# A change to a kernel

A Trainium2 kernel in raw Bass. Each change is traced through the code before it is run; then its result is given, and at the end why.

## The inputs

From the reference program:

~~~python
D_MODEL = 1024
BATCH = 1
SEQ = 1024
DEPTH = 2
EPS = 1e-6
D_ATT = D_MODEL // 2
D_HY = D_MODEL - D_ATT
ATT_HEADS = 4
ATT_V_DIM = D_ATT // ATT_HEADS
ATT_QK_DIM = ATT_V_DIM // 2
ROPE_DIM = ATT_QK_DIM // 4
ROPE_THETA = 500000.0
Q_BLOCK = 128
HY_SHORT_CONV = 3
HY_EMB_BANDS = 16
HY_EMB_DIM = 1 + 2 * HY_EMB_BANDS
HY_FILTER_FF = 64
HY_TARGET = 1e-2
HY_FAST_DECAY = 0.3
HY_SLOW_DECAY = 1.5
HY_MIN_DECAY = math.log(HY_TARGET) / HY_SLOW_DECAY
HY_MAX_DECAY = math.log(HY_TARGET) / HY_FAST_DECAY
IN_EVEN = 3 * D_ATT + 3 * D_HY
ML_HEADS = 4
ML_V_DIM = D_MODEL // ML_HEADS
ML_QK_DIM = ML_V_DIM // 2
ML_CHUNK = 128
SHORT_CONV = 3
ML_QK_W = 2 * ML_HEADS * ML_QK_DIM
IN_ODD = ML_QK_W + 2 * D_MODEL + 4 * ML_HEADS
N_GROUPS = 4
EXPERTS_PER_GROUP = 8
N_EXPERTS = N_GROUPS * EXPERTS_PER_GROUP
TOP_K = 2
D_EXPERT = D_MODEL // 2
MOE_BLOCK = 128
N_EVEN = (DEPTH + 1) // 2
N_ODD = DEPTH // 2
kernel_name = 'hybrid_diffattn_hyena_mlstm_hmoe_encoder'
~~~

The reference program's inputs, by name, type and shape:

~~~text
x: float32 [1, 1024, 1024]
mix_norm: float32 [2, 1024]
ffn_norm: float32 [2, 1024]
ev_w_in: float32 [1, 1024, 3072]
ev_q_norm: float32 [1, 64]
ev_k_norm: float32 [1, 64]
ev_lam_q1: float32 [1, 64]
ev_lam_k1: float32 [1, 64]
ev_lam_q2: float32 [1, 64]
ev_lam_k2: float32 [1, 64]
ev_subln: float32 [1, 128]
ev_hy_conv_w: float32 [1, 3, 1536]
ev_hy_conv_b: float32 [1, 1536]
ev_hy_f_w1: float32 [1, 33, 64]
ev_hy_f_b1: float32 [1, 64]
ev_hy_f_freq: float32 [1, 64]
ev_hy_f_w2: float32 [1, 64, 64]
ev_hy_f_b2: float32 [1, 64]
ev_hy_f_w3: float32 [1, 64, 1024]
ev_hy_skip: float32 [1, 512]
ev_w_out: float32 [1, 1024, 1024]
od_w_in: float32 [1, 1024, 3088]
od_conv_w: float32 [1, 3, 1024]
od_conv_b: float32 [1, 1024]
od_gate_b: float32 [1, 16]
od_out_norm: float32 [1, 1024]
od_w_out: float32 [1, 1024, 1024]
moe_wg: float32 [2, 1024, 4]
moe_bg: float32 [2, 4]
moe_we: float32 [2, 1024, 32]
moe_be: float32 [2, 32]
moe_w1: float32 [2, 32, 1024, 512]
moe_w3: float32 [2, 32, 1024, 512]
moe_w2: float32 [2, 32, 512, 1024]
~~~

## The kernel

This version passes the check below. Parts that the changes do not touch are left out, as marked.

~~~python
from collections import namedtuple
from contextlib import ExitStack
import numpy as np
import concourse.bass as bass
from concourse import mybir
F32 = mybir.dt.float32
F32R = mybir.dt.float32r
I32 = mybir.dt.int32
ALU = mybir.AluOpType
ACT = mybir.ActivationFunctionType
AX = mybir.AxisListType.X
P = 128
D = 1024
T = 1024
NT = T // P
KD = D // P
HALF = 512
EPS = 1e-6
AH = 4
# ... lines 20 to 23 left out
HC = 512 // P
# ... lines 25 to 28 left out
CH = 256
MH = 4
# ... lines 31 to 35 left out
GATE_ROWS = 6
# ... lines 37 to 47 left out
S_ATT, S_HY, S_OUT0, S_MOE0 = 0, 3, 6, 8
# ... lines 49 to 59 left out
def build(nc, I, out):
    ctx = ExitStack()
    with ctx:
# ... lines 63 to 77 left out
        def take(n):
            assert n <= POOL, n
            return pool[:n]
# ... lines 81 to 90 left out
        def sb(stack, name, shape, dt=F32, side=None):
            return stack.enter_context(nc.sbuf_tensor(name, shape, dt, side=side))
        xs = nc.dram_tensor("x_scratch", (T, D), F32).ap()
# ... lines 94 to 96 left out
        def sb_pair(stack, name, shape):
            at = -(-nc.sbuf_base // 32) * 32
            t = sb(stack, name, shape)
            return t, nc.alloc_sbuf_tensor_at(name + "_rest", shape, F32R, offset=at)
# ... lines 101 to 103 left out
        ones = sb(ctx, "ones", [P, P])
# ... lines 105 to 108 left out
        psum = ctx.enter_context(nc.psum_tensor("psum", [P, 8, 512], F32))
        def half_chunk(w, c0):
            return w[:, c0:c0 + HALF].rearrange("(k p) c -> p k c", p=P)
        def chunk_src(n):
# ... lines 113 to 122 left out
            layer, m = (0, n - S_MOE0) if n < S_ML else (1, n - S_MOE1)
# ... lines 124 to 145 left out
        def chunk_wait(pe, n):
            pe.wait_ge(chunk_in[n % RING], 16 * (n // RING + 1))
        def wide(n):
            return ring[:, n % RING, :].rearrange("p (k c) -> p k c", k=8)
        def wide_rest(n):
            return ring_rest[:, n % RING, :].rearrange("p (k c) -> p k c", k=8)
        def rest_of(out, whole, high):
            return nc.vector.tensor_tensor(out, whole, high.bitcast(F32), ALU.subtract)
        def idle_products(bank, n):
            for _ in range(n):
                nc.tensor.transpose(psum[:, bank, 0:P], ident[:], ident[:])
# ... lines 157 to 161 left out
        def attention_project(q, kH, kL, v, src, gain):
# ... lines 163 to 166 left out
            with ExitStack() as st:
# ... lines 168 to 174 left out
                wH = sb(st, "w_high_qk", [P, 2, 8, HALF], F32R)
                xH = sb(st, "x_high_qk", [P, 2, KD, P], F32R)
                xL = sb(st, "x_rest_qk", [P, 2, KD, P], F32R)
                ss, ms, sd, rs = (sb(st, f"{n}_x", [P, NT]) for n in ("ss", "ms", "sd", "rs"))
# ... lines 179 to 185 left out
                with nc.Block(no_gpsimd_drain=True) as block:
# ... lines 187 to 259 left out
                    def _(act):
# ... lines 261 to 305 left out
                        for i in range(STEPS):
# ... lines 307 to 317 left out
                            nc.scalar.activation(stat[:, 1, i % 2, :], stat[:, 0, i % 2, :], ACT.Sqrt,
                                                 scale=(64.0 if i < NT else 1.0)).then_inc(root_ok, 1)
# ... lines 320 to 333 left out
                    def _(dve):
# ... lines 335 to 384 left out
                        def row_norm(j):
                            if j < NT:
                                dve.wait_ge(row_root, j + 1)
                                nc.vector.reciprocal(rs[:, j:j + 1], sd[:, j:j + 1]).then_inc(row_recip, 1)
# ... lines 389 to 404 left out
                        for i in range(STEPS):
# ... lines 406 to 410 left out
                            ).then_inc(summed, 1)
                            dve.wait_ge(summed, i + 1)
# ... lines 413 to 430 left out
        def attention(q, kH, kL, v, o):
            (scored, max_neg, expd, comb, turned_lo, turned_hi, wt_lo, wt_hi, summed, o_copied, lam_in, lam_ok,
             chain, q_high, q_rest) = take(15)
            with ExitStack() as st:
# ... lines 435 to 450 left out
                with nc.Block(no_gpsimd_drain=True) as block:
                    @block.sync
                    def _(sp):
                        for n, name in enumerate(("ev_lam_q1", "ev_lam_q2", "ev_lam_k1", "ev_lam_k2")):
                            sp.dma_start(lam[:, n, :], I[name].partition_broadcast(P)).then_inc(lam_in, 16)
                    @block.tensor
                    def _(pe):
# ... lines 458 to 485 left out
                        def values(i, half):
# ... lines 487 to 494 left out
                            if half:
                                last.then_inc(summed, 1)
# ... lines 497 to 558 left out
                    def _(act):
# ... lines 560 to 566 left out
                        def move(i, half):
                            act.wait_ge(turned_hi if half else turned_lo, i + 1)
                            if i >= 2:
                                act.wait_ge(summed, i - 1)
                            nc.scalar.copy(wT[:, i % 2, 4 * half:4 * half + 4, :].rearrange("p k t -> p (k t)"),
                                           psum[:, TB, :]).then_inc(wt_hi if half else wt_lo, 1)
                        def keep(i):
                            h, j = divmod(i, NT)
                            act.wait_ge(summed, i + 1)
                            nc.scalar.activation(o[:, j, h * DV:(h + 1) * DV], psum[:, OB, (i % 2) * DV:(i % 2 + 1) * DV],
                                                 ACT.Copy, scale=r[:, i, 0:1]).then_inc(o_copied, 1)
# ... lines 578 to 594 left out
        def marks_at(layer):
            at, gates_at = (0, 2) if layer else (6, 4)
            A = xnL[:, at:at + 2, :].rearrange("p c n -> p (c n)").rearrange("p (k j s) -> p k j s", k=2, j=NT)
# ... lines 598 to 604 stand in the diff
            x_in, x_out, xn_out, gate_in = pool[25:28], pool[28:31], pool[31:33], pool[33:35]
            (ready, shifted, expd, picked, placed, factors, marked, listed, slots_ok, met, blank) = pool[35:46]
            logit_read, places_read, totalled = pool[46:49]
            slots, slot_gate, xg, M, F, gH, gL, incl, cst, tok = (
                lists.slots, lists.slot_gate, lists.xg, lists.M, lists.F, lists.gH, lists.gL, lists.incl, lists.cst,
                lists.tok)
# ... lines 611 to 622 stand in the diff
                else:
                    xr, sq = t("x_res", [P, 3, D])[:], t("sq", [P, D])[:]
                    xt = t("x_turned", [P, 2, KD, P])[:]
# ... lines 626 to 645 left out
                both = t("both", [P, NT, NE], F32R)
# ... lines 647 to 649 left out
                A, B = marks_at(layer)
# ... lines 651 to 653 left out
                MAGIC = 1.5 * 2.0 ** 23
                rows = xsrc.rearrange("(j p) d -> p j d", p=P)
# ... lines 656 to 661 stand in the diff
                    return slice(4 * half, 4 * half + 4)
                def cols(c):
                    return slice(512 * c, 512 * c + 512)
                def part(n):
                    return slice(2 * (n % PARTS), 2 * (n % PARTS) + 2)
# ... lines 667 to 670 left out
                def y_source(j, half):
                    if hs is None:
                        return yT[:, quad(half), j * P:(j + 1) * P]
                    return bank4(turn_bank(j, half))
                with nc.Block(no_gpsimd_drain=True) as block:
                    @block.sync
                    def _(sp):
# ... lines 678 to 690 left out
                        if hs is not None:
                            sp.dma_start(h_bc[:], head_gain.partition_broadcast(P)).then_inc(head_in, 16)
# ... lines 693 to 702 left out
                        for j in range(NT):
                            load_gate(j + 4)
                            sp.wait_ge(added, 2 * j + 2)
# ... lines 706 to 732 left out
                    def _(pe):
                        def turn_y(j, half):
# ... lines 735 to 741 left out
                            for k in range(4):
                                at = (4 * half + k) * P
                                last = nc.tensor.transpose(psum[:, turn_bank(j, half), k * P:(k + 1) * P], hs[:, j, at:at + P], ident[:])
                            last.then_inc(turned, 1)
                        def project(j, c):
                            if j >= 2:
                                pe.wait_ge(added, 2 * j - 3 + c)
                            for k in range(KD):
                                if c == 1 and k == (2 if j == NT - 1 else 4) and j:
                                    if j == NT - 1:
                                        early_places(1)
                                    logits(j - 1, 0)
# ... lines 754 to 761 stand in the diff
                        def turn_x(j, half):
                            if j and half == 0:
                                pe.wait_ge(copied_lo, j)
                                pe.wait_ge(copied_hi, j)
                            pe.wait_ge(added, 2 * j + half + 1)
# ... lines 767 to 836 left out
                        pe.wait_ge(marked, 4)
                        list_slots(7, 8).then_inc(listed, 1)
                        for j in range(NT):
# ... lines 840 to 848 stand in the diff
                        def split_y(j, half):
                            if j >= NT:
                                return
                            if j >= 2 and half == 0:
                                act.wait_ge(proj, 2 * j - 2)
                            if hs is not None:
                                act.wait_ge(turned, 2 * j + half + 1)
                            nc.scalar.copy(yH[:, j % 2, quad(half), :], y_source(j, half)).then_inc(y_high, 1)
                        def h_squares(j):
                            if hs is None or j >= NT:
# ... lines 859 to 865 left out
                        def h_roots(j):
# ... lines 867 to 869 left out
                            nc.scalar.activation(h_sd[:, j, :], h_ms[:, j, :], ACT.Sqrt).then_inc(h_root, 1)
                        def move(j):
# ... lines 872 to 874 left out
                            nc.scalar.copy(xt[:, j % 2, 0:4, :], bank4(XT)).then_inc(copied_lo, 1)
                        if hs is None:
                            split_y(0, 0)
                            split_w(0)
                            split_w(1)
# ... lines 880 to 885 stand in the diff
                            h_roots(0)
                            split_w(1)
# ... lines 888 to 900 left out
                        nc.scalar.copy(upperR[:], upper[:]).then_inc(ready, 1)
                        nc.scalar.copy(onesR[:], ones[:]).then_inc(ready, 1)
                        for j in range(NT):
# ... lines 904 to 912 left out
                            act.wait_ge(added, 2 * j + 2)
                            if j:
                                act.wait_ge(squared, j)
                            nc.scalar.activation(sq, xr[:, j % 3, :], ACT.Square,
                                                 accum_out=ss[:, j:j + 1]).then_inc(squared, 1)
                            act.wait_ge(mean_ok, j + 1)
                            nc.scalar.activation(sd[:, j:j + 1], ms[:, j:j + 1], ACT.Sqrt).then_inc(root_ok, 1)
# ... lines 920 to 927 left out
                    def _(dve):
                        V = nc.vector
                        did = Tally(chain)
                        def step(ins):
# ... lines 932 to 938 stand in the diff
                            if j >= NT:
                                return
                            dve.wait_ge(y_high, 2 * j + half + 1)
                            rest_of(yL[:, j % 2, quad(half), :], y_source(j, half), yH[:, j % 2, quad(half), :]
                                    ).then_inc(y_rest, 1)
                        def h_means(j):
                            if hs is None or j >= NT:
# ... lines 946 to 970 left out
                        def add(j, c):
# ... lines 972 to 974 left out
                            V.tensor_tensor(xr[:, j % 3, cols(c)], xr[:, j % 3, cols(c)], psum[:, 2 * (j % 2) + c, :],
                                            ALU.add).then_inc(added, 1)
                        def scale_of(j):
                            one_ = slice(j, j + 1)
                            dve.wait_ge(squared, j + 1)
                            V.tensor_scalar(ms[:, one_], ss[:, one_], 1.0 / D, EPS, ALU.mult, ALU.add).then_inc(mean_ok, 1)
                            h_scale(j + 3)
                            dve.wait_ge(root_ok, j + 1)
                            V.reciprocal(rs[:, one_], sd[:, one_]).then_inc(recip_ok, 1)
# ... lines 984 to 1059 left out
                        def pick_experts(js):
# ... lines 1061 to 1066 left out
                            V.tensor_tensor(both[:, js, :], M[:, 0, js, :], M[:, 1, js, :], ALU.add).then_inc(picked, 1)
# ... lines 1068 to 1150 left out
        def hyena_project(z, yT, xnH, o, gain, post, hidden, consts):
# ... lines 1152 to 1154 left out
            with ExitStack() as st:
                sq = sb(st, "sq_att", [P, 2, AH * DV])
                ss, ms, sd, rs = (sb(st, f"{n}_att", [P, NT, AH]) for n in ("ss", "ms", "sd", "rs"))
# ... lines 1158 to 1162 left out
                wH = sb(st, "w_high_hy", [P, 2, KD, P], F32R)
# ... lines 1164 to 1185 left out
                with nc.Block(no_gpsimd_drain=True) as block:
# ... lines 1187 to 1236 left out
                    def _(act):
# ... lines 1238 to 1269 left out
                        for i in range(STEPS):
# ... lines 1271 to 1283 left out
                            if i == MLP - 2:
                                act.wait_ge(squared, NT)
                                act.dma_start(w3b, I["hy_w3"][1]).then_inc(back_in, 16)
# ... lines 1287 to 1289 left out
                    def _(dve):
# ... lines 1291 to 1305 left out
                        def both_directions():
                            dve.wait_ge(mlp_in, 16 * 7)
                            dve.wait_ge(back_in, 16)
                            for s, op in ((0, ALU.add), (1, ALU.subtract)):
                                rows = slice(s * FF, (s + 1) * FF)
                                nc.vector.tensor_tensor(w3[rows, :], w3[rows, :], w3b[rows, :], op).then_inc(summed, 1)
# ... lines 1312 to 1315 left out
                        def scale(j):
                            dve.wait_ge(root_ok, j + 1)
                            dve.wait_ge(chain, did(nc.vector.reciprocal(rs[:, j, :], sd[:, j, :])))
# ... lines 1319 to 1322 left out
                            ins.then_inc(scaled, 1)
                        def split_w(i):
                            if i < STEPS:
                                dve.wait_ge(w_high, i + 1)
                                rest_of(block_of(wide_rest, i), block_of(wide, i), wH[:, i % 2, :, :]
                                        ).then_inc(w_rest, 1)
                        split_w(0)
                        for n in range(4):
                            dve.wait_ge(x_high, n + 1)
                            rest_of(xnL[x_piece(n)], xnT[x_piece(n)], xnH[x_piece(n)]).then_inc(x_rest, 1)
# ... lines 1333 to 1372 left out
        def hyena_filter(z, zT, hidden, consts, hs, hd, hinv, tab):
# ... lines 1374 to 1377 left out
            with ExitStack() as st:
# ... lines 1379 to 1384 left out
                with nc.Block(no_gpsimd_drain=True) as block:
                    @block.sync
                    def _(sp):
                        for kt in range(FT):
                            sp.dma_start(tab[:, kt, :, :, :], I["c_dft"][kt]).then_inc(tab_in, 16)
# ... lines 1390 to 1423 left out
                    def _(act):
# ... lines 1425 to 1430 left out
                        for n in range(NT):
# ... lines 1432 to 1438 left out
                            if n == 0:
                                act.wait_ge(sized, 1)
                                nc.scalar.activation(total[0:1, :], hs[0:1, 0, :], ACT.Abs).then_inc(patched, 1)
                            if n % 2 == 0:
                                act.wait_ge(turned, n + 1)
                                nc.scalar.copy(zT[:, n, :], psum[:, 4, :]).then_inc(moved[0], 1)
# ... lines 1445 to 1453 left out
                    def _(dve):
# ... lines 1455 to 1460 left out
                        for n in range(NT):
# ... lines 1462 to 1470 left out
                            if n % 2:
                                dve.wait_ge(turned, n + 1)
                                nc.vector.tensor_copy(zT[:, n, :], psum[:, 5, :]).then_inc(moved[1], 1)
                        larger(NT - 1)
                        dve.wait_ge(normed, 1)
                        nc.vector.tensor_scalar(row[:], psum[0:1, SUM, :], EPS, None, ALU.add).then_inc(row_ok, 1)
                        dve.wait_ge(normed, 2)
# ... lines 1478 to 1486 stand in the diff
                KR = sb(st, "filter_freq", [P, 8, CH])
                ZR = sb(st, "signal_freq", [P, 8, CH])
                G = sb(st, "freq_sums", [P, 8, CH])
                Wt = sb(st, "freq_back", [P, 2, 8, CH])
# ... lines 1491 to 1494 left out
                def inverse_table(kt, part, s):
                    return both[:, 8 * kt + 4 * part + s, 0:CH]
                def way_back(u):
                    c, kt, cols = of(u)
                    return both[:, 8 * kt:8 * kt + 8, CH:2 * CH] if c else Wt[:, kt, :, :]
                def back_bank(c, i):
                    return i if c else 4 + i
                COS, NSIN, NCOS1, SIN3 = 0, 1, 8, 9
                def forward_order(u, what):
                    return 8 * u + 4 * what
# ... lines 1505 to 1511 stand in the diff
                        sp.dma_start(skip[:], I["hy_skip"]).then_inc(skip_in, 16)
                        sp.wait_ge(done, forward_order(1, 0) + 4)
                        for kt in range(FT):
                            sp.dma_start(both[:, 8 * kt:8 * kt + 8, 0:CH], I["c_idft"][kt]).then_inc(inv_in[kt], 16)
                    @block.tensor
                    def _(pe):
                        def result(bank, half, kt, pieces):
                            n = 2 * len(pieces)
                            for i, (a, src, r) in enumerate(pieces):
                                for mt in range(2):
                                    last = nc.tensor.matmul(psum[:, bank, CH * half:CH * half + CH],
                                                            tab[:, kt, a, mt, :], src[:, 2 * r + mt, :],
# ... lines 1524 to 1543 left out
                        def forward(u, what, plan):
                            c, kt, cols = of(u)
                            for bank, halves in enumerate(plan):
                                n = forward_order(u, what) + bank
                                if n >= 4:
                                    pe.wait_ge(copied, n - 3)
                                for half, pieces in enumerate(halves):
                                    last = result(bank, half, kt, pieces)
                                last.then_inc(done, 1)
                        def inverse(u):
                            c, kt, cols = of(u)
                            W = way_back(u)
                            pe.wait_ge(inv_in[kt], 16)
                            pe.wait_ge(w_ok, u + 1)
                            for i in range(4):
                                if kt == 0 and c:
                                    pe.wait_ge(copied, forward_order(UNITS - 1, 1) + i + 1)
# ... lines 1561 to 1567 left out
                                last.then_inc(back, 1)
# ... lines 1569 to 1573 left out
                        inverse(0)
                        signal(2)
                        filter_(3)
# ... lines 1577 to 1582 stand in the diff
                        def keep(u, what):
                            for bank in range(4):
                                n = forward_order(u, what) + bank
                                act.wait_ge(done, n + 1)
                                if u and bank == 0:
                                    act.wait_ge(w_ok if what else k_done, u)
                                dst = (ZR if what else KR)[:, 2 * bank:2 * bank + 2, :]
                                nc.scalar.copy(dst.rearrange("p a b -> p (a b)"), psum[:, bank, :]).then_inc(copied, 1)
                        for u in range(UNITS):
                            keep(u, 0)
                            keep(u, 1)
                            if u == 0:
                                act.wait_ge(skip_in, 16)
# ... lines 1596 to 1601 stand in the diff
                        did = Tally(chain)
                        def op(out, a, b, how):
                            return did(V.tensor_tensor(out, a, b, how))
                        def four(tile):
                            return tile.rearrange("p (j s) c -> p j s c", s=2)
                        def turn_filter(u):
                            dve.wait_ge(copied, forward_order(u, 0) + 4)
                            op(G[:, 0:2, :], KR[:, 0:2, :], KR[:, 2:4, :], ALU.add)
                            n = op(G[:, 2:4, :], KR[:, 0:2, :], KR[:, 2:4, :], ALU.subtract)
                            dve.wait_ge(chain, n)
                            op(KR[:, 0:4, :], G[:, 0:4, :], KR[:, 4:8, :], ALU.add)
# ... lines 1613 to 1622 left out
                        def turn_signal(u):
                            dve.wait_ge(copied, forward_order(u, 1) + 4)
# ... lines 1625 to 1629 left out
                        def product(u):
                            f, h, g = four(ZR[:]), four(KR[:]), four(G[:])
                            if u >= 2:
                                dve.wait_ge(back, 4 * (u - 1))
# ... lines 1634 to 1641 left out
                            V.tensor_tensor(g[:, :, 1, :], g[:, :, 1, :], h[:, :, 0, :], ALU.add).then_inc(k_done, 1)
                            dve.wait_ge(k_done, u + 1)
                            dve.wait_ge(chain, did.n)
                        def turn_back(u):
                            op(ZR[:, 0:4, :], G[:, 0:4, :], G[:, 4:8, :], ALU.add)
                            n = op(ZR[:, 4:8, :], G[:, 0:4, :], G[:, 4:8, :], ALU.subtract)
                            dve.wait_ge(chain, n)
                            if u == 2:
# ... lines 1650 to 1656 stand in the diff
                                V.scalar_tensor_tensor(out=result_of(c, i),
                                                       in0=psum[:, back_bank(c, i), :].rearrange("p (s m) -> p s m", s=2),
                                                       scalar=hinv[:, ct:ct + 1], in1=times(z[:, ct, :], i % 2),
                                                       op0=ALU.mult, op1=ALU.add).then_inc(scaled, 1)
                        for u in range(UNITS):
                            turn_filter(u)
                            turn_signal(u)
                            product(u)
# ... lines 1665 to 1678 stand in the diff
        @phase
        def experts(layer, lists, total, y, yidx, oidx, w_over):
            (idx_ok, x_lo, x_hi, xh_ok, xl_ok, w_high, w_rest, w_used, silu_ok, hid_ok, h_turned, hh_ok, hl_ok,
             y_moved, met, yidx_ok) = take(16)
# ... lines 1683 to 1685 left out
            slots, slot_gate, ctrl, xg = lists.slots, lists.slot_gate, lists.ctrl, lists.xg
            over_slots, over_gate = lists.over_slots, lists.over_gate
            put, w_in, further_in = over_given[layer], over_w[layer], over_in[layer]
            got, gave = gather_in, 16 * NE * layer
            got_base = list(gathered)
            s0 = S_MOE1 if layer else S_MOE0
            with ExitStack() as st:
# ... lines 1693 to 1700 left out
                wH = sb(st, "wH" + nm, [P, 2, 4096], F32R)
# ... lines 1702 to 1760 left out
                with nc.Block(no_gpsimd_drain=True) as block:
                    @block.sync
                    def _(sp):
                        def load(slot_n, e, c):
                            sp.dma_start(ring[:, slot_n, :], expert_src(layer, e, c)).then_inc(chunk_in[slot_n], 16)
                        def freed(e, c):
                            sp.wait_ge(w_rest, 2 * chunk(e, c) + 2)
# ... lines 1768 to 1790 left out
                        def first_block(n):
                            e = sp.value_load(ctrl[0:1, 1:2], min_val=0, max_val=NE - 1)
                            for c in range(3):
                                sp.dma_start(w_over[c], expert_src(layer, e, c)).then_inc(w_in[c], 16)
                        def block(i):
                            e = sp.value_load(ctrl[0:1, bass.ds(i + 2, 1)], min_val=0, max_val=NE - 1)
                            sp.wait_ge(further_h, i + 1)
                            for c in range(2):
                                sp.dma_start(w_over[c], expert_src(layer, e, c)).then_inc(w_in[c], 16)
                            sp.wait_ge(further_y, i + 1)
                            sp.dma_start(w_over[2], expert_src(layer, e, 2)).then_inc(w_in[2], 16)
# ... lines 1802 to 1807 left out
                    def _(pool_e):
# ... lines 1809 to 1846 left out
                        ).then_inc(over_in[layer], 16)
# ... lines 1848 to 1874 left out
                    def _(pe):
                        def product(banks, xh, xl, b, e, c, half, ks):
                            q = 2 * chunk(e, c) + half
                            w3 = [half_of(w, b, e, c, half).rearrange("p (k c) -> p k c", k=len(ks)) for w in (wH, wL)]
                            pe.wait_ge(w_high, q + 1)
# ... lines 1880 to 1886 left out
                            pe.wait_ge(w_rest, q + 1)
# ... lines 1888 to 1995 left out
                    def _(act):
# ... lines 1997 to 2007 left out
                        def store_y(b, e, at_e, c):
# ... lines 2009 to 2013 left out
                            nc.scalar.activation(y[:, b, :], psum[:, 5:7, :].rearrange("p a b -> p (a b)"), ACT.Copy,
                                                 scale=slot_gate[:, bass.ds(e, 1)]).then_inc(y_moved, 1)
# ... lines 2016 to 2045 left out
                        def block(i):
# ... lines 2047 to 2051 left out
                            nc.scalar.activation(oy[:, 0:512], psum[:, 5, :], ACT.Copy,
                                                 scale=over_gate[:, bass.ds(i, 1)]).then_inc(ye_lo, 1)
# ... lines 2054 to 2173 left out
            def t(n, shape, dt=F32):
                return sb(m, n + nm, shape, dt, side="right")
# ... lines 2176 to 2193 left out
        def ml_values(vA, xnH, src, gain):
# ... lines 2195 to 2197 left out
            with ExitStack() as st:
# ... lines 2199 to 2201 left out
                ss, ms, sd, rs = (sb(st, f"{n}_ml", [P, NT]) for n in ("ss", "ms", "sd", "rs"))
                wH = sb(st, "w_high_v", [P, 2, KD, HALF], F32R)
# ... lines 2204 to 2206 left out
                PARTS = 4
# ... lines 2208 to 2381 left out
        def ml_gates(xnH, cols, colb, apr, so, qkH):
# ... lines 2383 to 2385 left out
            with ExitStack() as st:
                wH = sb(st, "w_high_o", [P, KD, HALF], F32R)
# ... lines 2388 to 2397 left out
                PARTS = 4
# ... lines 2399 to 2404 left out
                with nc.Block(no_gpsimd_drain=True) as block:
# ... lines 2406 to 2416 left out
                    def _(pe):
# ... lines 2418 to 2425 left out
                        def finish():
                            pe.wait_ge(moved, 3)
                            nc.tensor.matmul(psum[:, 7, 0:128], flip[:], cols[:, :, :, 32:36],
                                             start=True, stop=True).then_inc(flipped, 1)
                            pe.wait_ge(diag_ok, 1)
                            nc.tensor.matmul(psum[:, 4, 0:NT * GROWS], ones[0:GROWS, :],
                                             dg[:].rearrange("g c h -> g (c h)"), start=True, stop=True
                                             ).then_inc(flipped, 1)
# ... lines 2434 to 2492 left out
                    def _(dve):
# ... lines 2494 to 2502 left out
                        def with_bias(out, gate):
# ... lines 2504 to 2507 left out
                            back = psum[at:at + MH, GATE_ROWS:GATE_ROWS + 2, :].rearrange("p a b -> p (a b)")[:, ::-1]
# ... lines 2509 to 2671 left out
        def ml_scan(qkT, kn, vA, cols, colb, apr, hs):
# ... lines 2673 to 2675 left out
            with ExitStack() as st:
# ... lines 2677 to 2698 left out
                with nc.Block(no_gpsimd_drain=True) as block:
                    @block.sync
                    def _(sp):
# ... lines 2702 to 2709 left out
                        sp.wait_ge(w_ok, UNITS)
# ... lines 2711 to 2758 left out
                    def _(act):
                        def inter(u):
                            c, d, h, gi, n, col = unit(u)
                            if c:
# ... lines 2763 to 2765 left out
                                nc.scalar.activation(t1[:, u % 4, :], psum[:, QB[u % 2], 0:MVA], ACT.Copy,
                                                     scale=col(1)).then_inc(t_ok, 1)
                        def weight(u):
# ... lines 2769 to 2772 left out
                            nc.scalar.activation(wT[:, u % 3, :], e0[:, (u // MH) % 2, h, :], ACT.Exp, bias=col(0)
                                                 ).then_inc(w_ok, 1)
                        def scaled(u):
# ... lines 2776 to 2778 left out
                            nc.scalar.activation(hs[:, n, h * MV:(h + 1) * MV] if u < FIRST else nm, nm, ACT.Copy,
                                                 scale=den[:, (u // 2) % 2, 1, u % 2:u % 2 + 1]
                                                 ).then_inc(h_ok if u < FIRST else scaled_ok, 1)
                        for m in range(0, NT, 2):
                            act.wait_ge(k_turned, m + 1)
                            nc.scalar.copy(kn[:, key_chunk(m), :], psum[:, 4 + m % 4, :]).then_inc(k_lo, 1)
                        for u in range(UNITS):
# ... lines 2786 to 2790 left out
                            if u < FIRST:
                                act.wait_ge(s_ok, u + 1)
                                nc.scalar.copy(kq[:, n, h, :], psum[:, SB[u % 2], 0:P]).then_inc(kept, 1)
# ... lines 2794 to 2823 left out
                    def _(dve):
                        V = nc.vector
                        did = Tally(chain)
                        def bound(g):
                            c, d = divmod(g, 2)
                            dve.wait_ge(rows_in[c % 2], 32 * (c // 2 + 1))
                            if g >= 2:
                                dve.wait_ge(w_ok, MH * (g - 1))
# ... lines 2832 to 2834 left out
                        def weigh(u):
                            c, d, h, gi, n, col = unit(u)
                            dve.wait_ge(w_ok, u + 1)
# ... lines 2838 to 2843 left out
                        def finish(u):
                            c, d, h, gi, n, col = unit(u)
                            b = u % 2
                            dve.wait_ge(v_ok, u + 1)
                            if u >= 4:
                                if u - 4 < FIRST:
                                    dve.wait_ge(h_ok, u - 3)
                                else:
                                    dve.wait_ge(added_ok, u - 3 - FIRST)
                            if c:
                                dve.wait_ge(t_ok, u - 2 * MH + 1)
                                V.tensor_tensor(num[:, u % 4, :], t1[:, u % 4, :], psum[:, 4 + b, 0:MVA], ALU.add
                                                ).then_inc(num_ok, 1)
                            else:
                                V.tensor_copy(num[:, u % 4, :], psum[:, 4 + b, 0:MVA]).then_inc(num_ok, 1)
                            if u < STATED:
                                dve.wait_ge(cc_ok, u + 1)
                                if c:
                                    V.scalar_tensor_tensor(out=C[:, gi, :], in0=C[:, gi, :],
                                                           scalar=apr[:, c, 32 * d + h:32 * d + h + 1],
                                                           in1=psum[:, 6 + b, 0:MVA], op0=ALU.mult, op1=ALU.add
                                                           ).then_inc(c_ok, 1)
                                else:
                                    V.tensor_copy(C[:, gi, :], psum[:, 6 + b, 0:MVA]).then_inc(c_ok, 1)
                            if b:
                                g = (u // 2) % 2
                                q = num[:, 2 * g:2 * g + 2, MV:MVA]
                                size = den[:, g, 0, :].unsqueeze(2)
                                floor = (colb if d else cols)[:, 2, c, h - 1:h + 1].unsqueeze(2)
                                dve.wait_ge(num_ok, u + 1)
                                V.scalar_tensor_tensor(out=size, in0=q, scalar=-1.0, in1=q, op0=ALU.mult,
                                                       op1=ALU.max).then_inc(den_ok, 1)
                                dve.wait_ge(den_ok, u // 2 + 1)
                                dve.wait_ge(chain, did(V.tensor_tensor(size, size, floor, ALU.max)))
                                if u >= 5:
                                    if u - 4 < FIRST:
                                        dve.wait_ge(h_ok, u - 3)
                                    else:
                                        dve.wait_ge(scaled_ok, u - 3 - FIRST)
                                V.reciprocal(den[:, g, 1, :], den[:, g, 0, :]).then_inc(recip_ok, 1)
# ... lines 2884 to 2887 left out
                        for u in range(UNITS):
# ... lines 2889 to 2891 left out
                            if u:
                                finish(u - 1)
                        finish(UNITS - 1)
                end_phase()
        m0 = ctx.enter_context(ExitStack())
        with ExitStack() as mixer:
            with ExitStack() as att:
                q = sb(att, "q_turned", [P, AH, T], side="right")
                kH = sb(att, "k_high", [P, AH, T], F32R, side="right")
                kL = sb(att, "k_rest", [P, AH, T], F32R, side="right")
                v = sb(att, "v_att", [P, NT, 512], side="right")
                attention_project(q, kH, kL, v, I["x"], I["mix_norm"][0, :])
# ... lines 2904 to 2909 stand in the diff
                with ExitStack() as filt:
                    hidden = sb(filt, "hy_hidden", [P, T], side="right")
                    consts = [sb(filt, "hy_w3", [P, 512], side="right"), sb(filt, "hy_delta", [P, 512], side="right"),
                              sb(filt, "hy_tneg", [P, NT], side="right")]
                    with ExitStack() as proj:
                        hyena_project(z, yT, sb(proj, "xn_high", [P, KD, T], F32R, side="right"), o, I["ev_subln"],
                                      1.0 - (0.8 - 0.6), hidden, consts)
                    zT = sb(hy, "zT", [P, NT, 512])
                    both = xnT[:].rearrange("p k t -> p (k t)").rearrange("p (n c) -> p n c", c=512)
# ... lines 2919 to 2927 stand in the diff
        with ExitStack() as ml:
            vA = sb(ml, "ml_v", [P, NT, MH, MVA])
            with ExitStack() as proj:
                xnH = sb(proj, "xn_high1", [P, KD, T], F32R, side="right")
                ml_values(vA, xnH, xs, I["mix_norm"][1, :])
# ... lines 2933 to 2935 left out
                so = sb(proj, "ml_sigmoid_o", [P, 2, HALF], side="right")
# ... lines 2937 to 3045 left out
~~~

## The check

Each version is built for the chip and then run in the instruction-level simulator with its race detector on. The run must end, and the outputs must be finite and agree with the reference within bounds. A version can fail by a data race, a semaphore race, a deadlock, NaN or inf, wrong values, a read of memory that it has not written, or a refusal by the build. The simulator fills memory that was never written with NaN and refuses most reads of bytes that still belong to an earlier tile.

## Change 1, to the kernel above

~~~diff
--- before.py
+++ after.py
@@ -598,7 +598,7 @@
             B = xnL[:, gates_at, :].rearrange("p (n f e) -> p n f e", n=16, f=2)
             return A, B
         @phase
-        def out_route(name, yT, hs, head_gain, s0, xsrc, xdst, layer, lists):
+        def out_route(name, yT, hs, head_gain, s0, xsrc, xdst, layer, lists, early=None):
             (tab_in, head_in, proj, added, y_high, y_rest, w_high, w_rest, squared, mean_ok, root_ok, recip_ok, xn_ok,
              tr_lo, tr_hi, copied_lo, copied_hi, logit_ok, turned, h_squared, h_mean, h_root, h_scaled,
              chain) = take(24)
@@ -611,12 +611,17 @@
             with ExitStack() as st:
                 def t(n, shape, dt=F32):
                     return sb(st, f"{n}_route{name}", shape, dt)
-                plain, wH = sb_pair(st, f"w_high_route{name}", [P, 2, 8, HALF])
                 yH = t("y_high", [P, 2, KD, P], F32R)
                 yL = t("y_rest", [P, 2, KD, P], F32R)
+                ss, ms, sd, rs = (t(n, [P, NT]) for n in ("ss", "ms", "sd", "rs"))
+                if early:
+                    assert -(-nc.sbuf_base // 32) * 32 == early[1]
+                    t("w_room", [P, 2, 8, HALF])
+                    wH = early[0]
+                else:
+                    wH = t("w_high", [P, 2, 8, HALF], F32R)
                 g_bc = t("ffn_gain", [P, D])
                 xn = t("xn", [P, 2, D])
-                ss, ms, sd, rs = (t(n, [P, NT]) for n in ("ss", "ms", "sd", "rs"))
                 if hs is None:
                     xr, sq = xnT[:, 0:3, :], xnT[:, 3, :]
                     xt = xnT[:, 4:6, :].rearrange("p b (k t) -> p b k t", k=KD)
@@ -656,6 +661,7 @@
                 dst = xdst.rearrange("(j p) d -> p j d", p=P)
                 TABS = 16 * 6
                 PARTS = 4
+                split_before = 1 if early else 0
                 def head(h):
                     return slice(h * MV, (h + 1) * MV)
                 def quad(half):
@@ -754,8 +760,8 @@
                                     logits(j - 1, 1)
                                 if c == 0 and k % 4 == 0:
                                     pe.wait_ge(y_rest, 2 * j + k // 4 + 1)
-                                if j == 0 and k % 2 == 0:
-                                    pe.wait_ge(w_rest, PARTS * c + k // 2 + 1)
+                                if j == 0 and k % 2 == 0 and PARTS * c + k // 2 + 1 > split_before:
+                                    pe.wait_ge(w_rest, PARTS * c + k // 2 + 1 - split_before)
                                 last = split_product(psum[:, 2 * (j % 2) + c, :], (yH[:, j % 2, k, :], yL[:, j % 2, k, :]),
                                                      (wH[:, c, k, :], wide_rest(s0 + c)[:, k, :]), k == 0, k == KD - 1)
                             last.then_inc(proj, 1)
@@ -840,9 +846,12 @@
                             nc.tensor.matmul(psum[:, LB, TOTAL:TOTAL + NE], onesR[:], both[:, j, :], start=(j == 0), stop=(j == NT - 1))
                     @block.scalar
                     def _(act):
-                        nc.scalar.activation(sd[:, 0:1], ones[:, 0:1], ACT.Sqrt)
+                        if not early:
+                            nc.scalar.activation(sd[:, 0:1], ones[:, 0:1], ACT.Sqrt)
                         def split_w(n):
                             c = n // PARTS
+                            if early:
+                                return
                             if n % PARTS == 0:
                                 chunk_wait(act, s0 + c)
                             nc.scalar.copy(wH[:, c, part(n), :], wide(s0 + c)[:, part(n), :]).then_inc(w_high, 1)
@@ -880,6 +889,8 @@
                             split_y(0, 1)
                             split_w(2)
                             split_w(3)
+                            if early:
+                                nc.scalar.activation(sd[:, 0:1], ones[:, 0:1], ACT.Sqrt)
                         else:
                             h_squares(0)
                             split_w(0)
@@ -932,7 +943,10 @@
                             dve.wait_ge(chain, did(ins))
                         def split_w(n):
                             c = n // PARTS
-                            dve.wait_ge(w_high, n + 1)
+                            if n < split_before:
+                                return
+                            if not early:
+                                dve.wait_ge(w_high, n + 1)
                             rest_of(wide_rest(s0 + c)[:, part(n), :], wide(s0 + c)[:, part(n), :], wH[:, c, part(n), :]
                                     ).then_inc(w_rest, 1)
                         def split_y(j, half):
@@ -1478,9 +1492,9 @@
                         nc.vector.reciprocal(hinv[:], psum[:, SUM + 1, 0:HC]).then_inc(row_ok, 1)
                 end_phase()
         @phase
-        def hyena_transform(z, zT, both, tab, hinv, yT):
-            (done, copied, k_done, chain, skip_in, skipped, w_ok, back, added, scaled) = take(10)
-            inv_in = pool[10:12]
+        def hyena_transform(z, zT, both, tab, hinv, yT, wH):
+            (done, copied, k_done, chain, skip_in, skipped, w_ok, back, added, scaled, evacuated, w_high, summed) = take(13)
+            inv_in = pool[13:15]
             hs, hd = both[:, 0:NT, :], both[:, NT:2 * NT, :]
             with ExitStack() as st:
                 skip = sb(st, "hy_skip", [P, HC])
@@ -1505,7 +1519,11 @@
                 def times(row, h):
                     return row.rearrange("p (m s) -> p s m", s=4)[:, 2 * h:2 * h + 2, :]
                 def result_of(c, i):
-                    return (KR if c else G)[:, 2 * i:2 * i + 2, :]
+                    if c:
+                        return KR[:, 2 * i:2 * i + 2, :]
+                    return Wt[:, i // 2, 4 + 2 * (i % 2):6 + 2 * (i % 2), :]
+                def w_part(n):
+                    return slice(2 * (n % 4), 2 * (n % 4) + 2)
                 with nc.Block(no_gpsimd_drain=True) as block:
                     @block.sync
                     def _(sp):
@@ -1577,6 +1595,8 @@
                         inverse(1)
                         signal(3)
                         inverse(2)
+                        pe.wait_ge(evacuated, 1)
+                        idle_products(back_bank(0, 0), 80)
                         inverse(3)
                     @block.scalar
                     def _(act):
@@ -1596,6 +1616,15 @@
                                 for ct in range(HC):
                                     nc.scalar.activation(z[:, ct, :], z[:, ct, :], ACT.Copy, scale=skip[:, ct:ct + 1]
                                                          ).then_inc(skipped, 1)
+                        act.wait_ge(back, 8)
+                        for i in range(4):
+                            nc.scalar.activation(result_of(0, i).rearrange("p s m -> p (s m)"), psum[:, back_bank(0, i), :],
+                                                 ACT.Copy, scale=hinv[:, i // 2:i // 2 + 1]).then_inc(evacuated, 1)
+                        for n in range(8):
+                            c = n // 4
+                            if n % 4 == 0:
+                                chunk_wait(act, S_OUT0 + c)
+                            nc.scalar.copy(wH[:, c, w_part(n), :], wide(S_OUT0 + c)[:, w_part(n), :]).then_inc(w_high, 1)
                     @block.vector
                     def _(dve):
                         V = nc.vector
@@ -1650,7 +1679,8 @@
                                 dve.wait_ge(done, forward_order(3, 0) + 4)
                             quarter_turns(way_back(u), ZR[:, 0:2, :], ZR[:, 2:4, :], ZR[:, 4:6, :], ZR[:, 6:8, :], 1
                                           ).then_inc(w_ok, 1)
-                        def finish(c):
+                        def finish():
+                            c = 1
                             for i in range(4):
                                 ct = 2 * c + i // 2
                                 dve.wait_ge(back, 4 * (2 * c + 1) + i + 1)
@@ -1665,14 +1695,22 @@
                             turn_back(u)
                         dve.wait_ge(skipped, HC)
                         dve.wait_ge(w_ok, UNITS)
-                        finish(0)
-                        finish(1)
+                        dve.wait_ge(w_high, 1)
+                        did(rest_of(wide_rest(S_OUT0)[:, w_part(0), :], wide(S_OUT0)[:, w_part(0), :], wH[:, 0, w_part(0), :]))
+                        finish()
                     @block.gpsimd
                     def _(pool_e):
+                        pool_e.wait_ge(skipped, HC)
                         for n in range(2 * 4):
                             c, i = divmod(n, 4)
                             g = times(yT[:, 4 + 2 * c + i // 2, :], i % 2)
-                            pool_e.wait_ge(scaled, n + 1)
+                            if c == 0:
+                                pool_e.wait_ge(evacuated, i + 1)
+                                nc.gpsimd.tensor_tensor(result_of(0, i), result_of(0, i), times(z[:, i // 2, :], i % 2),
+                                                        ALU.add).then_inc(summed, 1)
+                                pool_e.wait_ge(summed, i + 1)
+                            else:
+                                pool_e.wait_ge(scaled, i + 1)
                             nc.gpsimd.tensor_tensor(g, g, result_of(c, i), ALU.mult).then_inc(added, 1)
                         pool_e.wait_ge(added, 2 * 4)
                 end_phase()
@@ -2904,6 +2942,8 @@
                 yT, yL = sb_pair(mixer, "yT", [P, KD, T])
                 o = yT[:, 4:8, :].rearrange("p k t -> p (k t)").rearrange("p (j c) -> p j c", j=NT)
                 attention(q, kH, kL, v, o)
+            early_at = -(-(nc.sbuf_base + 4 * HC * T + 4 * 4 * NT) // 32) * 32
+            early_w = (nc.alloc_sbuf_tensor_at("w_high_early", [P, 2, 8, HALF], F32R, offset=early_at), early_at)
             with ExitStack() as hy:
                 z = sb(hy, "z", [P, HC, T])
                 hinv = sb(hy, "hinv", [P, HC])
@@ -2919,9 +2959,9 @@
                     hs, hd = both[:, 0:NT, :], both[:, NT:2 * NT, :]
                     tab = sb(hy, "dft_tables", [P, FT, 10, 2, P])
                     hyena_filter(z, zT, hidden, consts, hs, hd, hinv, tab)
-                hyena_transform(z, zT, both, tab, hinv, yT)
+                hyena_transform(z, zT, both, tab, hinv, yT, early_w[0])
             lists0 = moe_lists(m0, 0)
-            out_route("0", yT, None, None, S_OUT0, I["x"], xs, 0, lists0)
+            out_route("0", yT, None, None, S_OUT0, I["x"], xs, 0, lists0, early_w)
         moe(0, xs, lists0)
         m0.close()
         hs = xnT[:].rearrange("p k t -> p (k t)").rearrange("p (j c) -> p j c", j=NT)
~~~

### Trace

**Step 1, the hunks in order.**
- `out_route` gains `early`. `wH` becomes either `early[0]` over the unused tile `w_room`, or a plain `t("w_high")`. `ss, ms, sd, rs` move ahead of it, and the name `plain` goes.
- `split_before` is 1 with `early`. The PE waits on `w_rest` shift by it.
- ACT `split_w` returns at once with `early`. The Sqrt warm-up moves. DVE `split_w` skips n=0 and drops its `w_high` wait.
- `hyena_transform` takes 13 semaphores, with `inv_in` at `pool[13:15]`, and receives `wH`.
- `result_of(0, i)` moves from `G` to `Wt`. PE adds a wait and 80 idle products in bank 4.
- ACT evacuates banks 4 to 7 and writes `wH`. DVE makes rest part 0, and `finish` keeps only c=1. Pool adds `z` and then multiplies.
- The caller places `early_w` and passes it on.

**Step 2, addresses.** Let B be the left base after `att` closes. `early_at` = B + 4·4·1024 + 128 = B+16512, and its size is 2·8·512·4 = 32768, so it ends at B+49280. In the hyena scope `z` takes B to B+16384, `hinv` 16 bytes, and `zT` (16384 bytes) follows to about B+32800. `Wt` holds two kt blocks and `both` sixteen rows, so FT is 2. `tab` is then 2·10·2·128·4 = 20480 bytes, to about B+53280. The early tile therefore covers only `zT` and `tab`, and misses `z`, `hinv`, `skip`, `KR`, `ZR`, `G` and `Wt`.

**Step 3, the same address in `out_route`.** `yH` and `yL` are 8192 bytes each, giving 16384. The four statistics are 32 bytes each, giving 128. The next tile is at B+16512, which the assert checks. `w_room` is 32768 bytes, so `g_bc` and later tiles stay clear. `moe_lists(m0, 0)` comes between. Its body is left out; the `side="right"` helper at lines 2174 and 2175 suggests that it leaves the left base alone.

**Step 4, does ACT overwrite `zT` or `tab` while PE still reads them?** PE runs `inverse(1)`, `signal(3)`, `inverse(2)`. `act.wait_ge(back, 8)` covers only `inverse(1)`, so that line alone would leave `signal(3)` open. But ACT first runs `keep(3, 1)`, whose last wait is `done` ≥ 8·3+4+3+1 = 32, the last forward result. The Trainium skill's TensorE page says matmuls complete in program order, so every forward read has ended. The inverses take their table from `both` through `inverse_table` and their signal from `way_back`; the matmul lines themselves are left out. Closed by `act.wait_ge(done, n + 1)`.

**Step 5, `Wt` as a result buffer.** `inverse(2)` carries the test `if kt == 0 and c`, and the old `finish(0)` waited for `back` 5 to 8, so units 0 and 1 are c=0. Both PE readers of `Wt` end at `back` 8. Units 2 and 3 write `both`. The targets are `Wt[:,0,4:6]`, `Wt[:,0,6:8]`, `Wt[:,1,4:6]` and `Wt[:,1,6:8]`, which are disjoint, at 2·256 = 512 elements each against a 512-element bank. DVE wrote these targets before `w_ok` 2, and ACT has passed `w_ok` ≥ 3 inside `keep(3, 1)`.

**Step 6, values.** The old form was `psum * hinv[ct] + times(z[ct])`. For c=0, ct is i//2. ACT now scales by `hinv[:, i // 2:i // 2 + 1]`, and Pool adds `times(z[:, i // 2, :], i % 2)`. Both views are [P, 2, 256] in the same s, m order. `hinv` comes from the previous phase. `z` is already multiplied by skip: `pool_e.wait_ge(skipped, HC)` waits for all 4 increments.

**Step 7, Pool trips.** At i=0 it waits `evacuated` 1, adds, increments `summed` to 1, waits for it, and multiplies into `yT`. At i=3 the values are 4 and 4. For c=1, i=0 waits `scaled` 1 and i=3 waits 4; `finish()` makes exactly 4. `added` reaches 8. All operands are SBUF, which GpSimd may access.

**Step 8, bank 4.** PE waits `evacuated` 1, which the bank-4 read signals on completion, and then transposes into bank 4. ACT may be reading banks 5 to 7, and DVE `finish` reads banks 0 to 3. The PSUM collision rule is per bank and quadrant, so nothing meets. `inverse(3)` uses banks 0 to 3, and nothing later in this phase reads bank 4.

**Step 9, is there a cycle?** PE waits for ACT's first evacuation, which needs `back` 8, `done` 32 and `w_ok` 3. `turn_back(2)` needs `done` 28, and `product(3)` needs `back` 8. All of these come from PE work before the new wait. DVE waits `w_high` 1 after every `w_ok`, and ACT gets there without `inverse(3)`. No ring closes.

**Step 10, weight chunks.** ACT waits for chunks 6 and 7 earlier than before. The sync queue of this phase loads neither, so an earlier phase must have issued them. `hyena_project` consumes 3 to 5 and would naturally free their slots, but the loader lines are left out, as are sync lines 678 to 690 of `out_route`. Nothing printed shows a late load, though nothing printed excludes one.

**Step 11, in-place rests.** The in-place pattern of `rest_of` means part 0 must be subtracted once only. DVE does it in the transform phase after `w_high` 1, when ACT's read of part 0 is complete. ACT's later copies read parts 1 to 7. `out_route` then returns for `n < split_before`. `w_part` and `part` give equal slices for PARTS = 4.

**Step 12, `w_rest` counts.** DVE signals for n = 1 to 7, leaving value n after part n. PE at c=0, k=0 has index 1, which is not above 1, so it does not wait. At k=2 it waits 1, at c=1, k=0 it waits 4, and at c=1, k=6 it waits 7. Each equals its part number. `wH` and part 0 come across the phase end. With `early` None all numbers are the old ones. A hidden wait for `w_rest` 8 would hang, but the printed slot reuse points at other semaphores.

**Step 13, the name `plain`.** No printed line uses it. Lines 626 to 645, 647 to 649 and 651 to 653 are unseen and support no verdict. The Sqrt warm-up still precedes the real writes of `sd` on ACT, and `sd` is allocated before it.

**Step 14, semaphore slots.** `take(13)` is pool 0 to 12 and `inv_in` is 13 and 14, so they are disjoint. The pool holds at least 49.

**Step 15, weighing.** The riskiest new access is ACT writing `wH` over `zT` and `tab`; the `done` wait of 32 in `keep(3, 1)` closes it. The remaining doubt lies in unseen lines: where chunk 7 is loaded, hidden `plain` or `w_rest` uses, and the base assert. The forecast is that the version passes.

Verdict before the run: it passes the check (chance of passing: 79 in 100).

### Result

The version passed the check. It also gave the right result on a Trainium2 chip.

## Why change 1 passed

A near version failed with a semaphore race:

~~~text
SemaphoreRace: Pool (I-5703) waits for semaphore $110 phase_sem0_10 >= 1, which can be met part-way through SP (I-5093) (incremented it to 16): on hardware the wait may pass before all of it has landed.
~~~

From that version to this one:

~~~diff
--- before.py
+++ after.py
@@ -1495,5 +1495,5 @@
         def hyena_transform(z, zT, both, tab, hinv, yT, wH):
             (done, copied, k_done, chain, skip_in, skipped, w_ok, back, added, scaled, evacuated, w_high, summed) = take(13)
-            inv_in = pool[10:12]
+            inv_in = pool[13:15]
             hs, hd = both[:, 0:NT, :], both[:, NT:2 * NT, :]
             with ExitStack() as st:
~~~

The easiest place to break was the semaphore numbering. `take(13)` hands out `pool[0]` to `pool[12]`, with `evacuated` as `pool[10]`, `w_high` as `pool[11]` and `summed` as `pool[12]`. The line `inv_in = pool[13:15]` keeps the two table-load semaphores clear of them.

The near version kept `pool[10:12]`, so `inv_in[0]` was `evacuated` and `inv_in[1]` was `w_high`. The message fits exactly. `phase_sem0_10` is `evacuated`, the Pool wait for 1 is `pool_e.wait_ge(evacuated, i + 1)` at i=0, and the SP instruction that took it to 16 is likely the load of `I["c_idft"][0]` with `.then_inc(inv_in[kt], 16)`. Pool could then add `z` into `Wt` before ACT had evacuated bank 4. By the same aliasing DVE's `dve.wait_ge(w_high, 1)` could pass before `wH` was written (not run).

The message states the rule: a wait must not be satisfiable part-way through a DMA's increment. The Trainium skill's DMA page agrees, since only the full 16 means that the data has landed.

The other risk, ACT writing `wH` over `zT` and `tab`, is closed by `act.wait_ge(done, n + 1)`. At u=3, what=1, bank=3 it waits for 32, after every forward matmul.

The trace in hindsight. The forecast was right. Step 14 decided the near version's case: indices 0 to 12 against 13 and 14. Step 4 closed the memory overlap with the recounted wait of 32. Recounts of the early tile (B+16512 to B+49280), the `w_rest` waits (1, 4 and 7) and `back` 8 agree with the code. Step 3 guessed at the hidden `moe_lists` body, step 10 rested on the left-out chunk loads, and steps 12 and 13 on hidden uses of `w_rest` and `plain`. The passing build settles the base assert and `plain`; the passing run settles the chunk loads and `w_rest` as far as the check and one chip result reach.

To carry over. When a change lengthens a `take(n)` list, recount the indices and compare them with every fixed `pool[a:b]` slice in the same phase. An overlap lets a DMA's increments of 16 meet a compute wait for 1.
